# Hybrid MLA/FoX/dilated/NSA trunk: earlier fetch of the first even attention job's values on the sync queue, and Pool weight splits interleaved with the MLP sums of squares

A Trainium2 kernel in raw Bass, reviewed for correctness before it was run.

## The reference

~~~python
import math
import jax, jax.numpy as jnp
from jax import lax
import numpy as np
D_MODEL = 1024
BATCH = 1
SEQ = 1024
DEPTH = 2
HEAD_DIM = 64
BLOCK_Q = 128
NEG_INF = -1e30
RMS_EPS = 1e-6
MLA_HEADS = 8
MLA_NOPE_DIM = 64
MLA_ROPE_DIM = 32
MLA_V_DIM = 64
MLA_Q_RANK = 256
MLA_KV_RANK = 128
ROPE_THETA = 10000.0
FOX_HEADS = 8
DIL_GROUPS = ((128, 1), (512, 4), (2048, 16))
DIL_HEADS = 4
DIL_WIDTH = 3 * DIL_HEADS * HEAD_DIM
NSA_HEADS = 4
NSA_CMP_LEN = 32
NSA_CMP_STRIDE = 16
NSA_CMP_HIDDEN = 256
NSA_SEL_BLOCK = 64
NSA_TOPK = 16
NSA_WINDOW = 512
NSA_FORCE_SCORE = 1e9
T5_BUCKETS = 32
T5_MAX_DIST = 2048
T5_HEADS = 3 * DIL_HEADS + NSA_HEADS
D_FF = 4 * D_MODEL
PLE_DIM = 256
EVEN_IN_SIZES = (MLA_Q_RANK, MLA_KV_RANK, MLA_ROPE_DIM,
                 FOX_HEADS * HEAD_DIM, FOX_HEADS * HEAD_DIM, FOX_HEADS * HEAD_DIM, FOX_HEADS)
EVEN_IN_WIDTH = MLA_Q_RANK + MLA_KV_RANK + MLA_ROPE_DIM + 3 * FOX_HEADS * HEAD_DIM + FOX_HEADS
EVEN_OUT_WIDTH = MLA_HEADS * MLA_V_DIM + FOX_HEADS * HEAD_DIM
ODD_IN_SIZES = (DIL_WIDTH, DIL_WIDTH, DIL_WIDTH, NSA_HEADS * HEAD_DIM,
                HEAD_DIM, HEAD_DIM, HEAD_DIM, HEAD_DIM, HEAD_DIM, HEAD_DIM, NSA_HEADS * 3)
ODD_IN_WIDTH = 3 * DIL_WIDTH + NSA_HEADS * HEAD_DIM + 6 * HEAD_DIM + NSA_HEADS * 3
ODD_OUT_WIDTH = DIL_HEADS * HEAD_DIM + NSA_HEADS * HEAD_DIM
N_EVEN = (DEPTH + 1) // 2
N_ODD = DEPTH // 2
kernel_name = "hybrid_mla_fox_dilated_nsa_trunk"
def rms_norm(x, g):
    x32 = x.astype(jnp.float32)
    y = x32 * lax.rsqrt(jnp.mean(x32 * x32, axis=-1, keepdims=True) + RMS_EPS)
    return (y * g.astype(jnp.float32)).astype(x.dtype)
def split_cols(y, sizes):
    idx, acc = [], 0
    for s in sizes[:-1]:
        acc += s
        idx.append(acc)
    return jnp.split(y, idx, axis=-1)
def t5_bucket(dist):
    n = jnp.maximum(dist, 0)
    max_exact = T5_BUCKETS // 2
    ratio = jnp.log(jnp.maximum(n, 1).astype(jnp.float32) / max_exact) / math.log(T5_MAX_DIST / max_exact)
    large = jnp.minimum(max_exact + (ratio * (T5_BUCKETS - max_exact)).astype(jnp.int32), T5_BUCKETS - 1)
    return jnp.where(n < max_exact, n, large)
def apply_rope(x, cos, sin):
    x1, x2 = jnp.split(x, 2, axis=-1)
    return jnp.concatenate([x1 * cos - x2 * sin, x2 * cos + x1 * sin], axis=-1).astype(x.dtype)
def dense_causal_attention(q, k, v, scale, cum_log_forget=None):
    B, S, H, _ = q.shape
    Dv = v.shape[-1]
    s_pos = jnp.arange(S)
    cum_k = None if cum_log_forget is None else jnp.transpose(cum_log_forget, (0, 2, 1))
    def one_block(i):
        q0 = i * BLOCK_Q
        t = q0 + jnp.arange(BLOCK_Q)
        qb = lax.dynamic_slice_in_dim(q, q0, BLOCK_Q, axis=1)
        logits = jnp.einsum('bqhd,bkhd->bhqk', qb, k, preferred_element_type=jnp.float32) * scale
        if cum_k is not None:
            cq = lax.dynamic_slice_in_dim(cum_k, q0, BLOCK_Q, axis=2)
            logits = logits + cq[..., None] - cum_k[:, :, None, :]
        logits = jnp.where(s_pos[None, :] <= t[:, None], logits, NEG_INF)
        p = jax.nn.softmax(logits, axis=-1)
        return jnp.einsum('bhqk,bkhd->bqhd', p.astype(v.dtype), v)
    out = lax.map(one_block, jnp.arange(S // BLOCK_Q))
    return jnp.moveaxis(out, 0, 1).reshape(B, S, H, Dv)
def dilated_attention(q, k, v, bias_table):
    B, S, G, H, Dh = q.shape
    scale = Dh ** -0.5
    k_groups = [k[:, :, g] for g in range(G)]
    v_groups = [v[:, :, g] for g in range(G)]
    offsets, group_bias = [], []
    for g, (w, d) in enumerate(DIL_GROUPS):
        offs = d * jnp.arange(w // d + 1)
        offsets.append(offs)
        group_bias.append(bias_table[t5_bucket(offs), g * H:(g + 1) * H].T)
    def one_block(i):
        q0 = i * BLOCK_Q
        t = q0 + jnp.arange(BLOCK_Q)
        qb = lax.dynamic_slice_in_dim(q, q0, BLOCK_Q, axis=1)
        outs, lses = [], []
        for g in range(G):
            idx = t[:, None] - offsets[g][None, :]
            valid = idx >= 0
            idx = jnp.maximum(idx, 0)
            kg = k_groups[g][:, idx]
            vg = v_groups[g][:, idx]
            logits = jnp.einsum('bqhd,bqkhd->bhqk', qb[:, :, g], kg, preferred_element_type=jnp.float32) * scale
            logits = logits + group_bias[g][None, :, None, :].astype(jnp.float32)
            logits = jnp.where(valid[None, None], logits, NEG_INF)
            lse = jax.nn.logsumexp(logits, axis=-1)
            p = jnp.exp(logits - lse[..., None])
            outs.append(jnp.einsum('bhqk,bqkhd->bqhd', p.astype(v.dtype), vg))
            lses.append(lse)
        wts = jax.nn.softmax(jnp.stack(lses, axis=0), axis=0)
        return jnp.einsum('gbhq,gbqhd->bqhd', wts.astype(v.dtype), jnp.stack(outs, axis=0))
    out = lax.map(one_block, jnp.arange(S // BLOCK_Q))
    return jnp.moveaxis(out, 0, 1).reshape(B, S, H, Dh)
def nsa_attention(q, k_cmp_src, v_cmp_src, k_sel, v_sel, k_win, v_win, gates, bias_table,
                  cmp_pos_k, cmp_pos_v, w1_k, w2_k, w1_v, w2_v):
    B, S, H, Dh = q.shape
    scale = Dh ** -0.5
    n_cmp = (S - NSA_CMP_LEN) // NSA_CMP_STRIDE + 1
    n_sel = S // NSA_SEL_BLOCK
    topk = min(NSA_TOPK, n_sel)
    cmp_start = jnp.arange(n_cmp) * NSA_CMP_STRIDE
    blk_idx = cmp_start[:, None] + jnp.arange(NSA_CMP_LEN)[None, :]
    def compress(src, pos, w1, w2):
        blocks = src[:, blk_idx] + pos
        return jax.nn.gelu(blocks.reshape(B, n_cmp, NSA_CMP_LEN * Dh) @ w1) @ w2
    kc = compress(k_cmp_src, cmp_pos_k, w1_k, w2_k)
    vc = compress(v_cmp_src, cmp_pos_v, w1_v, w2_v)
    cmp_end = cmp_start + NSA_CMP_LEN - 1
    sel_start = jnp.arange(n_sel) * NSA_SEL_BLOCK
    overlap = ((cmp_start[:, None] < sel_start[None, :] + NSA_SEL_BLOCK) &
               (cmp_start[:, None] + NSA_CMP_LEN > sel_start[None, :])).astype(jnp.float32)
    k_win_pad = jnp.pad(k_win, ((0, 0), (NSA_WINDOW, 0), (0, 0)))
    v_win_pad = jnp.pad(v_win, ((0, 0), (NSA_WINDOW, 0), (0, 0)))
    win_len = BLOCK_Q + NSA_WINDOW
    gather_rows = jax.vmap(lambda a, i: a[i])
    def one_block(i):
        q0 = i * BLOCK_Q
        t = q0 + jnp.arange(BLOCK_Q)
        qb = lax.dynamic_slice_in_dim(q, q0, BLOCK_Q, axis=1)
        gb = lax.dynamic_slice_in_dim(gates, q0, BLOCK_Q, axis=1)
        c_mask = cmp_end[None, :] <= t[:, None]
        logits = jnp.einsum('bqhd,bnd->bhqn', qb, kc, preferred_element_type=jnp.float32) * scale
        p_cmp = jax.nn.softmax(jnp.where(c_mask, logits, NEG_INF), axis=-1) * c_mask
        o_cmp = jnp.einsum('bhqn,bnd->bqhd', p_cmp.astype(vc.dtype), vc)
        importance = jnp.einsum('bhqn,nj->bqj', p_cmp, overlap)
        tb = t // NSA_SEL_BLOCK
        j = jnp.arange(n_sel)
        forced = (j[None, :] == 0) | (j[None, :] == tb[:, None]) | (j[None, :] == tb[:, None] - 1)
        causal_blk = sel_start[None, :] <= t[:, None]
        score = jnp.where(forced, NSA_FORCE_SCORE, jnp.where(causal_blk, importance, -NSA_FORCE_SCORE))
        _, sel = lax.top_k(score, topk)
        tok = (sel[..., None] * NSA_SEL_BLOCK + jnp.arange(NSA_SEL_BLOCK)).reshape(B, BLOCK_Q, topk * NSA_SEL_BLOCK)
        ks = gather_rows(k_sel, tok)
        vs = gather_rows(v_sel, tok)
        dist = t[None, :, None] - tok
        logits = jnp.einsum('bqhd,bqkd->bhqk', qb, ks, preferred_element_type=jnp.float32) * scale
        logits = logits + jnp.moveaxis(bias_table[t5_bucket(dist)], -1, 1).astype(jnp.float32)
        logits = jnp.where((dist >= 0)[:, None], logits, NEG_INF)
        o_sel = jnp.einsum('bhqk,bqkd->bqhd', jax.nn.softmax(logits, axis=-1).astype(vs.dtype), vs)
        kw = lax.dynamic_slice_in_dim(k_win_pad, q0, win_len, axis=1)
        vw = lax.dynamic_slice_in_dim(v_win_pad, q0, win_len, axis=1)
        s = q0 - NSA_WINDOW + jnp.arange(win_len)
        dist_w = t[:, None] - s[None, :]
        w_mask = (dist_w >= 0) & (dist_w < NSA_WINDOW) & (s[None, :] >= 0)
        logits = jnp.einsum('bqhd,bkd->bhqk', qb, kw, preferred_element_type=jnp.float32) * scale
        logits = logits + jnp.transpose(bias_table[t5_bucket(dist_w)], (2, 0, 1))[None].astype(jnp.float32)
        logits = jnp.where(w_mask[None, None], logits, NEG_INF)
        o_win = jnp.einsum('bhqk,bkd->bqhd', jax.nn.softmax(logits, axis=-1).astype(vw.dtype), vw)
        return gb[..., 0:1] * o_cmp + gb[..., 1:2] * o_sel + gb[..., 2:3] * o_win
    out = lax.map(one_block, jnp.arange(S // BLOCK_Q))
    return jnp.moveaxis(out, 0, 1).reshape(B, S, H, Dh)
def even_mixer(hn, cos, sin, w_in, q_norm, w_uq, kv_norm, w_ukv, forget_bias, w_out):
    B, S, _ = hn.shape
    c_q, c_kv, k_r, fq, fk, fv, f_logit = split_cols(hn @ w_in, EVEN_IN_SIZES)
    q = (rms_norm(c_q, q_norm) @ w_uq).reshape(B, S, MLA_HEADS, MLA_NOPE_DIM + MLA_ROPE_DIM)
    q_nope, q_rope = jnp.split(q, [MLA_NOPE_DIM], axis=-1)
    q_rope = apply_rope(q_rope, cos[:, :, None], sin[:, :, None])
    kv = (rms_norm(c_kv, kv_norm) @ w_ukv).reshape(B, S, MLA_HEADS, MLA_NOPE_DIM + MLA_V_DIM)
    k_nope, v_mla = jnp.split(kv, [MLA_NOPE_DIM], axis=-1)
    k_r = apply_rope(k_r, cos, sin)
    q_mla = jnp.concatenate([q_nope, q_rope], axis=-1)
    k_mla = jnp.concatenate([k_nope, jnp.broadcast_to(k_r[:, :, None], (B, S, MLA_HEADS, MLA_ROPE_DIM))], axis=-1)
    o_mla = dense_causal_attention(q_mla, k_mla, v_mla, (MLA_NOPE_DIM + MLA_ROPE_DIM) ** -0.5)
    log_f = jax.nn.log_sigmoid((f_logit + forget_bias).astype(jnp.float32))
    cum = jnp.cumsum(log_f, axis=1)
    shp = (B, S, FOX_HEADS, HEAD_DIM)
    o_fox = dense_causal_attention(fq.reshape(shp), fk.reshape(shp), fv.reshape(shp), HEAD_DIM ** -0.5, cum)
    o = jnp.concatenate([o_mla.reshape(B, S, -1), o_fox.reshape(B, S, -1)], axis=-1)
    return o @ w_out
def odd_mixer(hn, t5_bias, w_in, cmp_pos_k, cmp_pos_v, cmp_w1_k, cmp_w2_k, cmp_w1_v, cmp_w2_v, w_out):
    B, S, _ = hn.shape
    (dq, dk, dv, nq, k_cmp_src, v_cmp_src, k_sel, v_sel, k_win, v_win,
     gate_logit) = split_cols(hn @ w_in, ODD_IN_SIZES)
    G = len(DIL_GROUPS)
    shp = (B, S, G, DIL_HEADS, HEAD_DIM)
    o_dil = dilated_attention(dq.reshape(shp), dk.reshape(shp), dv.reshape(shp), t5_bias[:, :G * DIL_HEADS])
    gates = jax.nn.sigmoid(gate_logit.reshape(B, S, NSA_HEADS, 3))
    o_nsa = nsa_attention(nq.reshape(B, S, NSA_HEADS, HEAD_DIM), k_cmp_src, v_cmp_src, k_sel, v_sel,
                          k_win, v_win, gates, t5_bias[:, G * DIL_HEADS:],
                          cmp_pos_k, cmp_pos_v, cmp_w1_k, cmp_w2_k, cmp_w1_v, cmp_w2_v)
    o = jnp.concatenate([o_dil.reshape(B, S, -1), o_nsa.reshape(B, S, -1)], axis=-1)
    return o @ w_out
def setup_inputs(seed: int = 0) -> dict:
    key = jax.random.key(seed)
    ks = iter(jax.random.split(key, 40))
    def dense(shape, fan_in):
        return jax.random.normal(next(ks), shape, jnp.float32) * fan_in ** -0.5
    def gain(shape):
        return 1.0 + 0.05 * jax.random.normal(next(ks), shape, jnp.float32)
    x = jax.random.normal(next(ks), (BATCH, SEQ, D_MODEL), jnp.float32)
    p = jax.random.normal(next(ks), (DEPTH, BATCH, SEQ, PLE_DIM), jnp.float32)
    offset = jax.random.randint(next(ks), (BATCH, 1), 0, 1024, jnp.int32)
    positions = offset + jnp.arange(SEQ, dtype=jnp.int32)[None, :]
    return {
        "x": x,
        "p": p,
        "positions": positions,
        "t5_bias": 0.5 * jax.random.normal(next(ks), (T5_BUCKETS, T5_HEADS), jnp.float32),
        "ev_w_in": dense((N_EVEN, D_MODEL, EVEN_IN_WIDTH), D_MODEL),
        "ev_q_norm": gain((N_EVEN, MLA_Q_RANK)),
        "ev_w_uq": dense((N_EVEN, MLA_Q_RANK, MLA_HEADS * (MLA_NOPE_DIM + MLA_ROPE_DIM)), MLA_Q_RANK),
        "ev_kv_norm": gain((N_EVEN, MLA_KV_RANK)),
        "ev_w_ukv": dense((N_EVEN, MLA_KV_RANK, MLA_HEADS * (MLA_NOPE_DIM + MLA_V_DIM)), MLA_KV_RANK),
        "ev_forget_bias": jax.random.uniform(next(ks), (N_EVEN, FOX_HEADS), jnp.float32, 2.0, 5.0),
        "ev_w_out": dense((N_EVEN, EVEN_OUT_WIDTH, D_MODEL), EVEN_OUT_WIDTH),
        "od_w_in": dense((N_ODD, D_MODEL, ODD_IN_WIDTH), D_MODEL),
        "od_cmp_pos_k": 0.1 * jax.random.normal(next(ks), (N_ODD, NSA_CMP_LEN, HEAD_DIM), jnp.float32),
        "od_cmp_pos_v": 0.1 * jax.random.normal(next(ks), (N_ODD, NSA_CMP_LEN, HEAD_DIM), jnp.float32),
        "od_cmp_w1_k": dense((N_ODD, NSA_CMP_LEN * HEAD_DIM, NSA_CMP_HIDDEN), NSA_CMP_LEN * HEAD_DIM),
        "od_cmp_w2_k": dense((N_ODD, NSA_CMP_HIDDEN, HEAD_DIM), NSA_CMP_HIDDEN),
        "od_cmp_w1_v": dense((N_ODD, NSA_CMP_LEN * HEAD_DIM, NSA_CMP_HIDDEN), NSA_CMP_LEN * HEAD_DIM),
        "od_cmp_w2_v": dense((N_ODD, NSA_CMP_HIDDEN, HEAD_DIM), NSA_CMP_HIDDEN),
        "od_w_out": dense((N_ODD, ODD_OUT_WIDTH, D_MODEL), ODD_OUT_WIDTH),
        "norm_mix_pre": gain((DEPTH, D_MODEL)),
        "norm_mix_post": gain((DEPTH, D_MODEL)),
        "norm_mlp_pre": gain((DEPTH, D_MODEL)),
        "norm_mlp_post": gain((DEPTH, D_MODEL)),
        "w_mlp_up": dense((DEPTH, D_MODEL, D_FF), D_MODEL),
        "w_mlp_down": dense((DEPTH, D_FF, D_MODEL), D_FF),
        "ple_norm": gain((DEPTH, D_MODEL)),
        "w_ple_gate": dense((DEPTH, D_MODEL, D_MODEL), D_MODEL),
        "w_ple_proj": dense((DEPTH, PLE_DIM, D_MODEL), PLE_DIM),
    }
def reference(x, p, positions, t5_bias, ev_w_in, ev_q_norm, ev_w_uq, ev_kv_norm, ev_w_ukv, ev_forget_bias,
              ev_w_out, od_w_in, od_cmp_pos_k, od_cmp_pos_v, od_cmp_w1_k, od_cmp_w2_k, od_cmp_w1_v, od_cmp_w2_v,
              od_w_out, norm_mix_pre, norm_mix_post, norm_mlp_pre, norm_mlp_post, w_mlp_up, w_mlp_down,
              ple_norm, w_ple_gate, w_ple_proj):
    inv_freq = ROPE_THETA ** (-jnp.arange(0, MLA_ROPE_DIM, 2, dtype=jnp.float32) / MLA_ROPE_DIM)
    angles = positions.astype(jnp.float32)[..., None] * inv_freq
    cos, sin = jnp.cos(angles), jnp.sin(angles)
    h = x
    for i in range(DEPTH):
        j = i // 2
        hn = rms_norm(h, norm_mix_pre[i])
        if i % 2 == 0:
            mix = even_mixer(hn, cos, sin, ev_w_in[j], ev_q_norm[j], ev_w_uq[j], ev_kv_norm[j], ev_w_ukv[j],
                             ev_forget_bias[j], ev_w_out[j])
        else:
            mix = odd_mixer(hn, t5_bias, od_w_in[j], od_cmp_pos_k[j], od_cmp_pos_v[j], od_cmp_w1_k[j],
                            od_cmp_w2_k[j], od_cmp_w1_v[j], od_cmp_w2_v[j], od_w_out[j])
        h = h + rms_norm(mix, norm_mix_post[i])
        hn = rms_norm(h, norm_mlp_pre[i])
        m = jnp.square(jax.nn.relu(hn @ w_mlp_up[i])) @ w_mlp_down[i]
        h = h + rms_norm(m, norm_mlp_post[i])
        gate = jax.nn.sigmoid(rms_norm(h, ple_norm[i]) @ w_ple_gate[i])
        h = h + gate * (p[i] @ w_ple_proj[i])
    return h
_drawn_inputs = setup_inputs
def setup_inputs(seed=0):
    import zlib
    import numpy as np
    out = dict(_drawn_inputs(seed))
    spreads = {}
    factors = {'ev_q_norm': 3.706, 'od_cmp_pos_k': 8.0, 'ple_norm': 7.672}
    for name, (base, spread) in spreads.items():
        noise = np.random.default_rng([zlib.crc32(name.encode()), seed]).standard_normal(out[name].shape)
        drawn = base * np.exp(spread * noise) if base else spread * noise
        out[name] = __import__('jax').numpy.asarray(drawn.astype(out[name].dtype))
    for name, factor in factors.items():
        out[name] = (out[name] * factor).astype(out[name].dtype)
    return out
~~~

## The kernel before

This version passed the check below.

Parts that the change does not touch are left out, as marked.

~~~python
import math
from contextlib import ExitStack
import numpy as np
import concourse.bass as bass
from concourse import mybir
F32 = mybir.dt.float32
F32R = mybir.dt.float32r
I32 = mybir.dt.int32
ALU = mybir.AluOpType
ACT = mybir.ActivationFunctionType
P = 128
S = 1024
D = 1024
DC = D // P
NB = S // P
HALF = 512
HD = 64
KB = 1024
EPS = 1e-6
NEG = -1e30
ISCALE = 8.0
MLA_SCALE = 96 ** -0.5
HID_GROUP = 4
N_GROUPS = 4 * D // P // HID_GROUP
N_CMP = 63
WIN_BLOCKS = 4
SEL_W, WIN_W, DIL_W, D16_W = S, (WIN_BLOCKS + 1) * P, 2 * P, P
BROW = {"sel": 0, "win": 1152, "d1": 1920, "d4": 2304, "d16": 2688}
BROW_N = 2944
# ... lines 30 to 58 left out
EXTRA = {"mlpa0": [("brow", 0), ("brow", 1), ("brow", 2)], "in1c": [("gt", 0)]}
GELU_STEPS = 6
BEHIND = 3
BESIDE = ("x", "h0", "g0", "h1", "g1")
T_SLOTS = 2
MERGE_STEPS = 8
POOL_STEPS = 10
ROPE_KEY_STEPS = 3
DVE_ANGLE = 10
DVE_FZ = 11
DVE_ALL = 17
ACT_RELEASES = {"gt", "uqn", "ukv", "ukt", "out", "ple", "brow"}
DVE_RELEASES = {"cq", "misc", "foxv", "foxs", "odd", "odds", "oddk", "dil", "up", "down", "gate", "uqr", "ukw", "ukt"}
LOW_RANK = {"uqn", "uqr", "ukt", "ukv", "ukw"}
SPLIT = {"foxs", "foxv", "odds", "oddk"}
STORED = {"odd"} | SPLIT
# ... lines 75 to 143 left out
DILATED = ("d1", "d4", "d16")
NSA = ("cmp", "sel", "win")
SMALL = DILATED + ("cmp",)
TURN_LAG, VALUE_LAG, DILATED_LAG = 2, 5, 3
EVEN_JOBS = [("fox", p) for p in range(4)] + [("mla", p) for p in range(4)]
ODD_JOBS = ([(k, p) for p in range(2) for k in DILATED] + [("cmp", 0), ("cmp", 1)]
            + [("sel", 0), ("win", 0), ("sel", 1), ("win", 1)])
UNIT_STEPS = (0, 0, 1, 1, 2, 2, 3, 4)
MERGE_PIECES = 22
MERGE_FROM = 15
UP_SLOTS = 8
SPLIT_STEPS = {0: (0, 1), 1: (2,), 2: (3,), 3: (4, 5), 4: (6,), 5: (7,)}
# ... lines 156 to 197 left out
def build_attention():
# ... lines 199 to 201 left out
    for name, plan in (("even", EVEN_JOBS), ("odd", ODD_JOBS)):
        ph = Phase()
        ph.name, ph.jobs, ph.tasks = name, [], []
        for kind, pair in plan:
# ... lines 206 to 209 left out
            if kind in ("sel", "win") and (kind, pair) != ("sel", 0):
                j.values = "kept" if pair else "spare"
            j.turned = earlier(lambda x: x.values in ("ring", "spare"))
            j.stacked = earlier(lambda x: x.kind not in DILATED and (kind != "sel" or x.kind != "cmp" or x.pair == 0))
            j.place = int(kind == "cmp" and pair == 1)
# ... lines 215 to 218 left out
            ph.jobs.append(j)
            n["load"][j.slot] += {"loaded": 3, "ring": 2, "spare": 2}.get(j.values, 0) * (kind not in DILATED)
            j.load, j.head, j.bias, j.raw, j.ops = n["load"][j.slot], [0, 0], [0, 0], [0, 0], [0, 0]
            for e in range(2):
# ... lines 223 to 286 left out
    def group(first, size, half=None, whole=False):
# ... lines 288 to 291 left out
        return groups[-1]
    for ph in phases.values():
        ts = ph.tasks
        ph.steps = []
        get = lambda k: ts[k] if 0 <= k < len(ts) else None
        merging = []
        for s in range(len(ts) + VALUE_LAG + 2 + MERGE_PIECES + 2 * NB):
            st = Phase()
            st.logits, st.turn, st.values, st.norm, st.out, st.start = get(s), get(s - TURN_LAG), None, None, None, None
            if st.logits and st.logits.first_of_head and st.logits.e == 0:
                st.start = st.logits.job
# ... lines 303 to 307 left out
            if ended and ended is ended.chunk.tasks[1] and (ended.e == 1 or ended.kind not in DILATED):
                st.values = ended.chunk
                if ended.chunk.closes:
                    st.norm = ended.chunk.half
# ... lines 312 to 330 left out
            st.spare = None
            if st.logits and st.logits.job.values == "spare" and st.logits.e == 0 and st.logits.i < 4:
                st.spare = st.logits.job
            if st.start and st.start.values == "ring":
                st.start.vgroups = [group(g, 4, whole=st.start.kind in DILATED) for g in range(2)]
            if st.turn:
# ... lines 337 to 345 left out
            ph.steps.append(st)
    for n, j in enumerate(x for x in jobs if x.values == "spare"):
        j.spared = n
    for t in tasks:
        t.pb_turned = tasks[t.pb_free].turned if t.pb_free >= 0 else 0
    for c in chunks:
        c.d = max([g.tr for t in c.tasks for g in t.groups])
    for ph in phases.values():
        end = Phase()
        end.tasks, end.chunks = ph.tasks[-1].no + 1, ph.jobs[-1].chunks[-1].no + 1
# ... lines 356 to 365 left out
def program(nc, ins, out):
# ... lines 367 to 369 left out
    with ctx:
# ... lines 371 to 373 left out
        def sem(name):
            return ctx.enter_context(nc.semaphore(name))
        H = sb("H", [P, DC, S], 0)
        XH = sb("XH", [P, DC, S], 32, F32R)
        XL = sb("XL", [P, DC, S], 64, F32R)
        XF = sb("XF", [P, DC, S], 64)
        UP = sb("UP", [P, UP_SLOTS, S], 64)
        UPR = sb("UPR", [P, UP_SLOTS, S], 64, F32R)
        HH = sb("HH", [P, HID_GROUP, S], 96, F32R)
        HL = sb("HL", [P, HID_GROUP, S], 112, F32R)
        PP = sb("PP", [P, DC, S], 96)
        M = sb("M", [P, DC, S], 128)
        T = sb("T", [P, 2, S], 160)
        HALVES = sb("HALVES", [P, 2, 2, S], 160, F32R)
        TL, QR = HALVES[:, 0], HALVES[:, 1]
        Q = sb("Q", [P, 2, S], 168)
        R = sb("R", [P, S], 176)
        RAW = sb("RAW", [P, 2, S], 180)
        WH = sb("WH", [P, 2, S], 188, F32R)
        WL = sb("WL", [P, 2, S], 196, F32R)
        CQ = sb("CQ", [P, 3, S], 96)
        CQH = sb("CQH", [P, 3, S], 0, F32R)
        CKVL = sb("CKVL", [P, 1, S], 12, F32R)
        CQL = sb("CQL", [P, 2, S], 16, F32R)
        MISC1 = sb("MISC", [P, 1, S], 132)
        MISC = MISC1[:, 0]
        CS = sb("CS", [P, S], 136)
        ANG = sb("ANG", [P, 3, S], 140)
        POS = sb("POS", [P, S], 152, I32)
        KR = sb("KR", [P, S], 156)
        COS = sb("COS", [P, S], 128)
        SIN = sb("SIN", [P, S], 144)
        KT = sb("KT", [P, S], 152)
        RC = sb("RC", [P, S], 148)
        PRAW = sb("PRAW", [P, 2, S], 48)
        X1H = sb("X1H", [P, DC, S], 128, F32R)
        X1L = sb("X1L", [P, DC, S], 96, F32R)
        PB = sb("PB", [P, 4, S], 0)
        PBS = sb("PBS", [P, 8, 256], 0)
        RV = sb("RV", [P, S], 24)
        BIAS = sb("BIAS", [P, 2, S], 16)
        SPREAD = [sb("SPREAD0", [P, HALF], 178), sb("SPREAD1", [P, HALF], 46)]
        RQ = sb("RQ", [P, S], 28)
        RK = sb("RK", [P, S], 76)
        QK = sb("QK", [P, 2, 4, S], 96, F32R)
        VS = sb("VS", [P, 2, NB, 2 * P], 128, F32R)
        PT = sb("PT", [P, 2, 2, 8, 256], 144, F32R)
        QH = [sb("QH0", [P, 2, S], 32, F32R), sb("QH1", [P, 2, S], 8, F32R)]
        QL = [sb("QL0", [P, 2, S], 64, F32R), sb("QL1", [P, 2, S], 16, F32R)]
        QF = [sb("QF0", [P, 2, S], 64), sb("QF1", [P, 2, S], 16)]
        BIASD = sb("BIASD", [P, 2, 2, 256], 28)
        PTC = sb("PTC", [HD, 2, 2, 256], 172, F32R)
        VF = sb("VF", [P, 2, NB, P], 40)
        PF = sb("PF", [P, 2, 3, 256], 72)
        CORR = sb("CORR", [P, HALF], 176)
        O = sb("O", [P, S], 92)
        DU = [sb("DU0", [P, 3, S], 160), sb("DU1", [P, 3, S], 48)]
        DW = sb("DW", [P, 3, S], 80)
        ZS = sb("ZS", [P, 3, 2, 2, NB], 60)
        ZD = sb("ZD", [P, 3, 2, NB], 60.375)
        ZW = sb("ZW", [P, 3, 2, NB], 60.5625)
        ZM = sb("ZM", [P, 2, NB], 60.75)
        ZL = sb("ZL", [P, 2, NB], 60.8125)
        CMPMASK = sb("CMPMASK", [P, NB * HD], 92)
        CMPX = sb("CMPX", [P, 2, S + 32], 32)
        CBF = sb("CBF", [P, 2, 16, HD], 41)
        HIDF = sb("HIDF", [P, 2, 2, HD], 49)
        HIDT = sb("HIDT", [P, 2, 2, HD], 50)
        HIDU = sb("HIDU", [P, 2, 2, HD], 51)
        W2K = sb("W2K", [P, 2, P], 52)
        W2V = sb("W2V", [P, 2, HD], 53)
        POSC = sb("POSC", [P, 16, 2], 54)
        GTT = sb("GTT", [12, S], 55)
        W1 = sb("W1", [P, 8, S], 0)
        BRS = sb("BRS", [16, BROW_N], 108)
        ONEHOT = sb("ONEHOT", [33, BROW_N], 96)
        o = 204.0
        IDENT = sb("IDENT", [P, P], o)
        ONES = sb("ONES", [P, P], o + 0.5)
        IDR = sb("IDR", [P, P], o + 1, F32R)
        MKR = sb("MKR", [P, P], o + 1.5, F32R)
        GAINS = sb("GAINS", [P, 10, DC], o + 2)
        QKVG = sb("QKVG", [P, 3], o + 2.3125)
        CONST = sb("CONST", [P, 8], o + 2.34375)
        NML = sb("NML", [P, 2, 32], o + 3.5)
        NM, L = NML[:, 0], NML[:, 1]
        PICK = sb("PICK", [P, 2], o + 2.375)
        RL = sb("RL", [P, 16], o + 2.5)
        GT = sb("GT", [P, NB, 12], o + 2.625)
        KCH = sb("KCH", [P, HD], o + 3, F32R)
        KCL = sb("KCL", [P, HD], o + 3.25, F32R)
        VCS = sb("VCS", [HD, 2 * P], o + 1, F32R)
        T5 = sb("T5", [33, 16], o + 3.75)
        RT = sb("RT", [P, NB], o + 3.8125)
        ps = lambda name, shape: ctx.enter_context(nc.psum_tensor(name, shape, F32))
        ACC = ps("ACC", [P, 2, S])
        TR = ps("TR", [P, 2, HALF])
        OP = ps("OP", [P, 2, HALF])
        dram = lambda name, shape: nc.dram_tensor(name, shape, F32, kind="Internal").ap()
# ... lines 473 to 501 left out
        s_evD = sem("s_evD")
        s_store = [sem("s_store0"), sem("s_store1")]
        s_hi = sem("s_hi")
        s_lo = sem("s_lo")
# ... lines 506 to 508 left out
        s_hid = sem("s_hid")
        s_rope = sem("s_rope")
        s_sq = sem("s_sq")
        s_sqs = sem("s_sqs")
# ... lines 513 to 593 left out
        N_CONST = 4
        block = ctx.enter_context(nc.Block())
        rounds = [("x", 8), ("cq", 2), ("ckv", 1), ("m0", 2), ("h0", 8), ("n0", 2), ("g0", 8), ("x1", 8),
                  ("m1", 2), ("h1", 8), ("n1", 2), ("g1", 8)]
        summed = {"m0": 0, "n0": 6, "m1": 12, "n1": 18}
        SUM = T[:, 1]
        PART = T[:, 0, 0:HALF]
# ... lines 601 to 611 left out
        GAIN = {"x": 0, "x1": 1, "m0": 2, "m1": 3, "h0": 4, "h1": 5, "n0": 6, "n1": 7, "g0": 8, "g1": 9}
        applies, x0 = {}, 0
        for name, n in (("x", 8), ("cq", 3), ("h0", 8), ("g0", 8), ("x1", 8), ("h1", 8), ("g1", 8)):
            applies[name] = x0
            x0 += n
        resids = {"m0": 0, "n0": 8, "ga0": 16, "m1": 24, "n1": 32, "ga1": 40}
        tcount = {"m0": 0, "n0": 8, "m1": 16, "n1": 24}
        EVEN, ODD = phases["even"].end, phases["odd"].end
        segs_first = {n: segs[g].iters[0][0] for n, g in
                      {"x": "in0a", "h0": "mlpa0", "g0": "gate0", "x1": "in1p", "h1": "mlpa1", "g1": "gate1"}.items()}
        seg_end = {n: s.iters[-1][-1].tiles_end for n, s in segs.items()}
        dilated = [j for j in phases["odd"].jobs if j.kind in DILATED]
        mix = segs["mix"].iters[0]
# ... lines 625 to 656 left out
        def rows_of_head(e):
            return slice(e * HD, (e + 1) * HD)
        def value_halves(x):
            x = x.rearrange("p b (x f) -> p b x f", f=HD)
# ... lines 661 to 689 left out
        def _(sp):
            def weights(name, units_of=slice(None)):
                seg = segs[name]
                def body(it):
                    for pos in range(len(seg.iters[0]))[units_of]:
                        us = [row[pos] for row in seg.iters]
                        slot = us[0].no % 2
# ... lines 697 to 708 left out
            def head_loads(j, e):
# ... lines 710 to 714 left out
                for r in range(2 if j.kind != "cmp" else 0):
                    for half in range(2):
# ... lines 717 to 720 left out
                        load(QK[rows_of_head(r), e, 2 + half].bitcast(F32), src, s_head[e])
            def values_in(j):
                if j.no > 1:
                    sp.wait_ge(s_pv, j.free)
# ... lines 725 to 730 left out
            def attention(name):
# ... lines 732 to 755 left out
                    sp.wait_ge(s_zw, 16 * (p + 1))
                    wait(sp, s_pm, POOL_STEPS * p)
                    for g in range(3):
                        for e in range(2):
                            load(DW[rows_of_head(e), g], z_weights[p, g, e:e + 1].to_broadcast([HD, S]), s_dw)
                if name == "odd":
                    for n in range(6):
                        if n < 4:
                            weights("mix", slice(3 * n + 3, 3 * n + 4))
                        if n:
                            sums_out(dilated[n - 1])
                            if dilated[n - 1].kind == "d16":
                                sums_in(dilated[n - 1])
                            if n < 5:
                                dilated_bias(dilated[n + 1])
                        if n < 4:
                            weights("mix", slice(3 * n + 4, 3 * n + 6))
                        if n == 3:
                            weights_in(dilated[2])
                last_bias = None
                for j in ph.jobs:
                    if j.kind in DILATED:
                        last_bias = j
                        continue
                    before = j.before if j is not ph.jobs[0] else None
                    if j.kind == "mla" and j.pair == 0:
                        up_stored(sp)
                    if j.values == "loaded":
                        values_in(j)
                    elif j.values:
                        if j.values != "kept" and j.turned:
                            if j.turned.values == "spare":
                                sp.wait_ge(s_vt, 2 * j.turned.spared + 2)
                            else:
                                sp.wait_ge(s_tr, j.turned.vgroups[-1].tr)
                        if j.values != "kept":
                            for e in range(2):
                                load(RV[rows_of_head(e)], y_v[0 if j.kind == "sel" else 1], s_load[j.slot])
                    for e in range(2):
                        if j.kind == "mla":
                            wait(sp, s_ops, j.ops[e] - 4)
                            load(RQ[0:64], y_qn[j.pair, rows_of_head(e)], s_mq)
                            r0 = (2 * j.pair + e) % 4 * 32
                            load(RQ[64:96], y_qr[j.pair // 2, r0:r0 + 32], s_mq)
                            load(RK[0:64], y_kn[j.pair, rows_of_head(e)], s_mq)
                            load(RK[64:96], y_kr, s_mq)
                            if before.kind == "fox" and e == 0:
                                sp.wait_ge(s_ttr, before.tasks[NB - 1].no + 1)
                                load(BIAS[:, 0], ins["mlamask"], s_mask)
                            continue
                        if before:
                            if j.kind == "cmp":
                                sp.wait_ge(s_tile, seg_end["mix"])
                            else:
                                sp.wait_ge(s_qk, j.stacked.tasks[NB * e + NB - 1].no + 1)
# ... lines 811 to 835 left out
            def p_load(l):
                sp.wait_ge(s_tile, segs[f"mlpz{l}"].iters[0][HID_GROUP - 1].tiles_end)
                sp.dma_start(PRAW[:], ins["pT"][l].rearrange("c p s -> p c s")).then_inc(s_pload, 16)
            weights("in0a", slice(0, 1))
            sp.dma_start(GAINS[:], ins["gains"]).then_inc(s_gain, 16)
            load_h(sp, 0)
            load_h(sp, 1)
            weights("in0a", slice(1, 2))
            load_h(sp, 2)
            load_h(sp, 3)
            for dst, key in ((CONST, "const"), (IDENT, "ident"), (QKVG, "qkvg")):
                sp.dma_start(dst[:], ins[key]).then_inc(s_const, 16)
            sp.dma_start(KR[:, 0:P], ins["mask"]).then_inc(s_const, 16)
            sp.dma_start(T5[0:32, :], ins["t5"]).then_inc(s_t5, 16)
            sp.dma_start(POS[:], bass.AP(ins["positions"].tensor, 0, [[0, P], [1, S]])).then_inc(s_pos, 16)
            weights("in0a", slice(2, None))
            weights("in0p")
            weights("in0d")
            weights("in0b")
            sp.wait_ge(s_dve, DVE_ALL)
            for g in range(4):
                load(COS[32 * g:32 * g + 32], CS[0:32], s_cs)
                load(SIN[32 * g:32 * g + 32], CS[32:64], s_cs)
            weights("in0c")
            t = segs["in0b"].iters[0][0].tiles[0]
            sp.wait_ge(s_store[t.pair], 16 * t.store[t.pair])
            sp.wait_ge(s_x, applies["cq"] + 3)
            job = phases["even"].jobs[0]
            for e in range(2):
                head_loads(job, e)
            weights("up0")
            sp.wait_ge(s_tile, segs["up0"].iters[0][1].tiles_end)
            sp.wait_ge(s_misc, 32)
            for e in range(2):
                load(BIAS[:, e], y_f[e:e + 1].to_broadcast([P, S]), s_bias[e])
            for t in segs["up0"].iters[0][2].tiles[0:4]:
                sp.wait_ge(s_evA, t.act)
                sp.wait_ge(s_evD, t.dve)
                for hl, x in enumerate((UPR[:, up_slot[t] % UP_SLOTS].bitcast(F32), up_buffer(t, 1))):
                    sp.dma_start(y_mlav[hl, :, 2 * t.idx:2 * t.idx + 2].rearrange("p b f -> p (b f)"), x)\
                        .then_inc(s_up[(up_slot[t] + hl) % UP_SLOTS], 16)
            sp.wait_ge(s_rope, ROPE_KEY_STEPS + 2)
            for k in range(2):
                sp.wait_ge(s_store[k], 16 * tiles[seg_end["in0c"] - 1].store[k])
            attention("even")
            weights("out0", slice(0, 2))
            sp.wait_ge(s_tile, segs["out0"].iters[0][0].tiles_end)
            sp.dma_start(ONEHOT[:], ins["onehot"]).then_inc(s_t5, 16)
            weights("out0", slice(2, None))
            for name in ("mlpa0", "mlp0", "mlpz0"):
                weights(name)
            p_load(0)
            weights("ple0")
            weights("gate0")
            weights("in1p")
            sp.wait_ge(s_tile, seg_end["gate0"])
            sp.dma_start(POSC[:], ins["posc"]).then_inc(s_cl, 16)
            sp.dma_start(W2K[:], ins["w2k"]).then_inc(s_cl, 16)
            sp.dma_start(W2V[:], ins["w2v"]).then_inc(s_cl, 16)
            sp.wait_ge(s_hsp, 16 * DC)
            sp.wait_ge(s_x, applies["x1"] + DC)
            sp.wait_ge(s_sq, squares["x1"] + DC)
            for which in range(2):
                sp.dma_start(W1[:, 4 * which:4 * which + 4], ins["w1"][which]).then_inc(s_w1, 16)
            weights("in1q", slice(0, 1))
            for t in (u.tiles[0] for u in segs["in1p"].iters[0][0:2]):
                sp.wait_ge(s_store[t.pair], 16 * t.store[t.pair])
            for which in range(2):
                src = y_odd[6, 64 * which:64 * which + 64]
                sp.dma_start(CMPX[0:64, which, 0:S], src).then_inc(s_cl, 16)
                sp.dma_start(CMPX[64:128, which, 0:S - 1], src[:, 1:S]).then_inc(s_cl, 16)
            sp.dma_start(GTT[:], y_odd[7, 0:12]).then_inc(s_cl, 16)
            weights("in1q", slice(1, None))
            weights("in1c")
            sp.wait_ge(s_bd, 16 * 6)
# ... lines 911 to 913 left out
            sp.dma_start(CMPMASK[:], ins["cmpmask"]).then_inc(s_bd, 16)
            weights("mix", slice(0, 3))
            last = tiles[seg_end["in1q"] - 1]
            sp.wait_ge(s_store[0], 16 * last.store[0])
            sp.wait_ge(s_store[1], 16 * last.store[1])
            sp.wait_ge(s_vst, 32)
            attention("odd")
# ... lines 921 to 923 left out
            p_load(1)
            weights("ple1")
            weights("gate1")
            store_out("ga1")
        @block.gpsimd
        def _(pool):
# ... lines 930 to 932 left out
            pool.wait_ge(s_ones, 2)
            def weights(name, after=None, units_of=slice(None)):
                seg = segs[name]
                def body(it):
                    for pos in range(len(seg.iters[0]))[units_of]:
                        us = [row[pos] for row in seg.iters]
                        slot = us[0].no % 2
# ... lines 940 to 950 left out
                run(pool, seg.n, body)
            def sum_squares(name, chunks):
                n = summed[name]
                for c in chunks:
# ... lines 955 to 959 left out
            def attention(name, out):
# ... lines 961 to 969 left out
                def split_head(j, e, pieces):
                    for piece in pieces:
                        part, half, low = piece // 4, piece // 2 % 2, piece % 2
                        raw, cols = (RQ, RK)[part], slice(half * HALF, (half + 1) * HALF)
                        hi, lo = QK[:, e, 2 * part, cols], QK[:, e, 2 * part + 1, cols]
                        if piece == 0:
# ... lines 976 to 982 left out
                def outputs(h):
                    j = h.job
                    if j.kind in DILATED or j.kind == "cmp" or h.e == 0:
                        return
                    cols = slice(h.h * HALF, (h.h + 1) * HALF)
                    xh, xl = XH[:, j.chunk, cols], XL[:, j.chunk, cols]
                    total = XF[:, j.chunk, cols]
# ... lines 990 to 1007 left out
                def merged(p, h):
                    cols, n = slice(h * HALF, (h + 1) * HALF), 2 * p + h + 1
                    pool.wait_ge(s_pm, 5 * n)
                    nc.gpsimd.tensor_copy(XH[:, p, cols], DU[p][:, 0, cols]).then_inc(s_px, 1)
# ... lines 1012 to 1014 left out
                def merge(j, k):
# ... lines 1016 to 1023 left out
                    m = n + 5 * h
                    cols = slice(h * HALF, (h + 1) * HALF)
                    u = DU[p][:, 0, cols]
                    if k == 0:
# ... lines 1028 to 1042 left out
                for st in ph.steps:
                    if st.ended is not None and st.ended + 2 < len(mix):
                        split_unit(mix[st.ended + 2])
                    if st.logits is ph.tasks[-5]:
                        weights(out, units_of=slice(0, 2))
                    if st.split:
                        split_head(*st.split)
# ... lines 1050 to 1055 left out
                    if st.out:
                        outputs(st.out)
                    for j, k in st.merge:
                        merge(j, k)
            weights("in0a", units_of=slice(0, 2))
            pool.wait_ge(s_const, 16 * N_CONST)
            nc.gpsimd.tensor_copy(IDR[:], IDENT[:]).then_inc(s_ones, 1)
            nc.gpsimd.tensor_copy(MKR[:], KR[:, 0:P]).then_inc(s_ones, 1)
            nc.gpsimd.tensor_tensor(PICK[:], IDENT[:, 0:64:32], IDENT[:, 64:128:32], ALU.add).then_inc(s_pick, 1)
            weights("in0a", units_of=slice(2, None))
            for name in ("in0p", "in0d", "in0b", "in0c", "up0"):
                weights(name)
            last = tiles[seg_end["up0"] - 1]
            pool.wait_ge(s_evD, last.dve)
            pool.wait_ge(s_misc, 32)
            pool.wait_ge(s_split, segs["up0"].iters[0][-1].no + 1)
            nc.gpsimd.memset(RQ[96:128], 0.0).then_inc(s_ones, 1)
            pool.wait_ge(s_ones, 5)
            up_stored(pool)
            nc.gpsimd.memset(RK[96:128], 0.0).then_inc(s_ones, 1)
            pool.wait_ge(s_ones, 6)
            attention("even", "out0")
            weights("out0", lambda pos: sum_squares("m0", range(pos - 2, pos - 1)), slice(2, None))
            sum_squares("m0", range(6, 7))
            for name in ("mlpa0", "mlp0"):
                weights(name)
            weights("mlpz0", lambda pos: sum_squares("n0", range(2 * pos - 12, 2 * pos - 10)))
            sum_squares("n0", range(4, 7))
            weights("ple0")
            weights("gate0")
            weights("in1p")
            pool.wait_ge(s_tile, seg_end["gate0"])
            pool.wait_ge(s_split, segs["in1p"].iters[0][-1].no + 1)
            nc.gpsimd.memset(CMPX[0:64, :, S:S + 32], 0.0).then_inc(s_cz, 1)
            pool.wait_ge(s_cz, 1)
            nc.gpsimd.memset(CMPX[64:128, :, S - 1:S + 32], 0.0).then_inc(s_cz, 1)
            pool.wait_ge(s_cz, 2)
            for name in ("in1q", "in1c"):
                weights(name)
            attention("odd", "out1")
            weights("out1", lambda pos: sum_squares("m1", range(2 * pos - 4, 2 * pos - 2)), slice(2, None))
            sum_squares("m1", range(4, 7))
            for name in ("mlpa1", "mlp1"):
                weights(name)
            weights("mlpz1", lambda pos: sum_squares("n1", range(2 * pos - 12, 2 * pos - 10)))
            sum_squares("n1", range(4, 7))
            weights("ple1")
            weights("gate1")
        @block.tensor
        def _(pe):
            def operands(src):
                return {"x": (XH, XL), "hid": (HH, HL), "cq": (CQH[:, 0:2], CQL),
                        "ckv": (CQH[:, 2:3], CKVL), "p": (XH[:, 6:8], XL[:, 6:8]),
                        "x1": (X1H, X1L)}[src]
            def evacuated(ts, it):
                for s, what in ((s_evA, "act"), (s_evD, "dve")):
                    vals = [tiles[t.no - t.back].released()[what] if t.no > 1 else 0 for t in ts]
                    need(pe, s, vals, it)
            def three_pass(acc, k0, kn, ws, wl_, xh, xl, first, last):
                mm = None
                for k in range(k0, kn):
                    for w, x in ((ws, xh), (ws, xl), (wl_, xh)):
                        for h in range(2):
                            mm = nc.tensor.matmul(acc[:, h * HALF:(h + 1) * HALF], w(k), x[:, k, h * HALF:(h + 1) * HALF],
                                                  start=first and k == k0 and w is ws and x is xh,
                                                  stop=last and k == kn - 1 and w is wl_)
                return mm
            def compress():
                pe.wait_ge(s_w1, 16 * 2)
                pe.wait_ge(s_cb, 1)
                pe.wait_ge(s_ln, rnd["x1"][0] + 1)
                for which, acc in ((0, OP), (1, TR)):
                    for c in range(2):
                        for m in range(16):
# ... lines 1130 to 1199 left out
            def by_tokens():
# ... lines 1201 to 1203 left out
                tr.then_inc(s_rtt, 1)
                us = segs["in0c"].iters[0]
                for n, u in enumerate(us):
                    slot, ts = u.no % 2, us[n | 1].tiles
# ... lines 1208 to 1293 left out
            def attention(name):
# ... lines 1295 to 1318 left out
                def logits(t):
# ... lines 1320 to 1336 left out
                    wait(pe, s_ttr, t.acc_free)
                    if t.job.values == "spare" and e == 0 and t.i in (4, 5):
                        pe.wait_ge(s_vl, 2 * t.job.spared + 2)
                    elif t.job.spare and e == 0 and t.i == 4:
# ... lines 1341 to 1363 left out
                def turn(t):
                    pe.wait_ge(s_exp, t.no + 1)
                    w = HD if t.kind == "cmp" else P
                    for g in t.groups:
# ... lines 1368 to 1372 left out
                        tr.then_inc(s_tr, 1)
                def values(c):
                    j, col = c.job, c.c % 2 * 256
                    pe.wait_ge(s_ptD, c.d)
                    if j.values == "spare" and c is j.chunks[0]:
                        pe.wait_ge(s_vl, 2 * j.spared + 2)
                    elif j.values == "loaded" and c is j.chunks[0]:
                        pe.wait_ge(s_load[j.slot], 16 * j.load)
                    if c.opens and name == "odd" and c.job is dilated[0]:
# ... lines 1382 to 1421 left out
                def project(u, k):
                    t, slot = u.tiles[0], u.no % 2
                    n = mix.index(u)
                    def passes(halves):
                        for m, (w, x) in enumerate(((WH, X1H), (WH, X1L), (WL, X1H))):
                            for h in halves:
                                cols = slice(h * HALF, (h + 1) * HALF)
                                mm = nc.tensor.matmul(ACC[:, t.pair, cols], w[:, slot, k * P:(k + 1) * P], x[:, k, cols],
                                                      start=k == 0 and m == 0, stop=k == DC - 1 and m == 2)
# ... lines 1431 to 1445 left out
                for st in ph.steps:
# ... lines 1447 to 1450 left out
                    if st.logits is ph.tasks[0] and name == "even":
                        last = tiles[seg_end["up0"] - 1]
                        pe.wait_ge(s_evA, last.act)
                        pe.wait_ge(s_evD, last.dve)
                        pe.wait_ge(s_ln, 3)
                    if st.logits:
                        logits(st.logits)
                    if st.values:
                        values(st.values)
                    if st.norm and st.norm.spare:
                        turn_spread(st.norm)
# ... lines 1462 to 1541 left out
            weights("in1c", keys_of_blocks)
            last = tiles[seg_end["in1c"] - 1]
            pe.wait_ge(s_evD, last.dve)
            pe.wait_ge(s_evA, last.act)
# ... lines 1546 to 1549 left out
        def _(act):
# ... lines 1551 to 1596 left out
            up_kinds = ("uqn", "uqr", "ukv", "ukw", "ukt")
            def store(ts, it):
                t = ts[0]
                if t.kind == "dil":
# ... lines 1601 to 1603 left out
                if t.kind in up_kinds:
# ... lines 1605 to 1618 left out
                    elif t.kind == "uqr":
                        act.wait_ge(s_rope, ROPE_KEY_STEPS + t.idx // 2 + 1)
                    else:
                        act.wait_ge(s_evD, t.dve)
# ... lines 1623 to 1628 left out
                if t.kind in SPLIT:
                    nc.scalar.activation(QR[:, t.pair], TL[:, t.pair].bitcast(F32), ACT.Copy).then_inc(s_hi, 1)
                    need(act, s_lo, [x.split for x in ts], it)
                    if t.kind == "foxv":
                        g = t.idx % 2
                        act.dma_start(y_foxv[t.idx // 2, :, :, 4 * g:4 * g + 4].rearrange("h p b f -> p h (b f)"),
                                      HALVES[:, :, t.pair].bitcast(F32)).then_inc(s_store[t.pair], 16)
                        return
                    y = y_foxs if t.kind == "foxs" else y_odds
                    act.dma_start(y[bass.ds(at(t.idx, step, it), 1)].rearrange("o h p s -> p (o h) s"),
                                  HALVES[:, :, t.pair].bitcast(F32)).then_inc(s_store[t.pair], 16)
                    return
                act.dma_start(y_odd[bass.ds(at(t.idx, step, it), 1)].rearrange("o p s -> (o p) s"),
                              QR[:, t.pair].bitcast(F32)).then_inc(s_store[t.pair], 16)
            def mlp(ts, it):
                t = ts[0]
# ... lines 1645 to 1651 left out
            def attention(name):
# ... lines 1653 to 1700 left out
                for st in ph.steps:
                    if name == "odd" and st.logits and st.logits is dilated[0].tasks[8]:
                        last = tiles[seg_end["in1q"] - 1]
                        for k in range(2):
                            act.wait_ge(s_store[k], 16 * last.store[k])
                        act.wait_ge(s_vst, 32)
                    if st.out:
# ... lines 1708 to 1710 left out
                    if st.turn is ph.tasks[0] and name == "even":
                        for k in range(2):
                            act.wait_ge(s_store[k], 16 * tiles[seg_end["in0c"] - 1].store[k])
                        act.wait_ge(s_misc, 32)
                        act.wait_ge(s_rope, ROPE_KEY_STEPS + 2)
                    if st.turn:
                        turned(st.turn)
# ... lines 1718 to 1764 left out
            tile_loop("in0d", store)
            act.wait_ge(s_rope, ROPE_KEY_STEPS)
            act.dma_start(y_kr, KR[0:32]).then_inc(s_misc, 16)
            act.wait_ge(s_dve, DVE_ALL)
# ... lines 1769 to 1774 left out
            def layer_end(l):
# ... lines 1776 to 1814 left out
                def stream(c):
# ... lines 1816 to 1818 left out
                    if c == 6:
                        act.wait_ge(s_tile, seg_end[f"ple{l}"])
                    high(f"g{l}", c, XH)
                    square(f"g{l}", c, H[:, c])
# ... lines 1823 to 1864 left out
        def _(dve):
            V_ = nc.vector
# ... lines 1867 to 1879 left out
            def residual(name, then):
                inverse_rms(name)
                if name[0] == "m":
                    dve.wait_ge(s_evA, tiles[seg_end[f"out{name[1]}"] - 1].act)
                for c in range(8):
                    t0 = tcount[name] + c
# ... lines 1886 to 1980 left out
            def rotate(ts, it):
# ... lines 1982 to 1994 left out
                if t.idx % 2 == 0:
# ... lines 1996 to 1998 left out
                    return
                dve.wait_ge(s_rope, ROPE_KEY_STEPS + t.idx // 2)
                V_.tensor_tensor(KT[:], room(t), SIN[:], ALU.mult).then_inc(s_evD, 1)
                dve.wait_ge(s_evD, t.dve)
                V_.tensor_tensor(up_buffer(t), up_buffer(t), KT[:], ALU.add).then_inc(s_rope, 1)
            def attention(name):
                ph = phases[name]
# ... lines 2006 to 2211 left out
            dve.wait_ge(s_ones, 4)
            V_.tensor_tensor(KT[0:32], MISC[32:64], CS[32:64], ALU.mult).then_inc(s_rope, 1)
            V_.tensor_tensor(KR[0:32], MISC[0:32], CS[0:32], ALU.mult).then_inc(s_rope, 1)
            dve.wait_ge(s_rope, 2)
            V_.tensor_tensor(KR[0:32], KR[0:32], KT[0:32], ALU.add).then_inc(s_rope, 1)
            tile_loop("in0b", projection)
            dve.wait_ge(s_rtt, 1)
# ... lines 2219 to 2411 left out
def kernel(**inputs):
# ... lines 2413 to 2416 left out
    ins = {k: nc.dram_tensor(f"in_{k}", v.shape, mybir.dt.from_np(v.dtype), kind="ExternalInput").ap()
           for k, v in arrays.items()}
    out = nc.dram_tensor("out", (DC, P, S), F32, kind="ExternalOutput").ap()
# ... lines 2420 to 2424 left out
~~~

## The change

The change takes the first FoX job's value loads out of the even attention loop and issues them before the MLA value stores, so that they no longer queue behind the evacuation of the MLA value tiles. The waits on the rope steps and on the in0c stores move up with them, and the loop is told to skip the load for job 0. On Pool, the first `ple` weight unit is split before the last sum-of-squares chunk of `n0` and `n1`, so that TensorE finds weights ready sooner.

~~~diff
--- before.py
+++ after.py
@@ -779,9 +779,9 @@
                         continue
                     before = j.before if j is not ph.jobs[0] else None
                     if j.kind == "mla" and j.pair == 0:
                         up_stored(sp)
-                    if j.values == "loaded":
+                    if j.values == "loaded" and j.no:
                         values_in(j)
                     elif j.values:
                         if j.values != "kept" and j.turned:
                             if j.turned.values == "spare":
@@ -867,17 +867,18 @@
             sp.wait_ge(s_tile, segs["up0"].iters[0][1].tiles_end)
             sp.wait_ge(s_misc, 32)
             for e in range(2):
                 load(BIAS[:, e], y_f[e:e + 1].to_broadcast([P, S]), s_bias[e])
+            sp.wait_ge(s_rope, ROPE_KEY_STEPS + 2)
+            for k in range(2):
+                sp.wait_ge(s_store[k], 16 * tiles[seg_end["in0c"] - 1].store[k])
+            values_in(job)
             for t in segs["up0"].iters[0][2].tiles[0:4]:
                 sp.wait_ge(s_evA, t.act)
                 sp.wait_ge(s_evD, t.dve)
                 for hl, x in enumerate((UPR[:, up_slot[t] % UP_SLOTS].bitcast(F32), up_buffer(t, 1))):
                     sp.dma_start(y_mlav[hl, :, 2 * t.idx:2 * t.idx + 2].rearrange("p b f -> p (b f)"), x)\
                         .then_inc(s_up[(up_slot[t] + hl) % UP_SLOTS], 16)
-            sp.wait_ge(s_rope, ROPE_KEY_STEPS + 2)
-            for k in range(2):
-                sp.wait_ge(s_store[k], 16 * tiles[seg_end["in0c"] - 1].store[k])
             attention("even")
             weights("out0", slice(0, 2))
             sp.wait_ge(s_tile, segs["out0"].iters[0][0].tiles_end)
             sp.dma_start(ONEHOT[:], ins["onehot"]).then_inc(s_t5, 16)
@@ -1079,10 +1080,12 @@
             sum_squares("m0", range(6, 7))
             for name in ("mlpa0", "mlp0"):
                 weights(name)
             weights("mlpz0", lambda pos: sum_squares("n0", range(2 * pos - 12, 2 * pos - 10)))
-            sum_squares("n0", range(4, 7))
-            weights("ple0")
+            sum_squares("n0", range(4, 6))
+            weights("ple0", units_of=slice(0, 1))
+            sum_squares("n0", range(6, 7))
+            weights("ple0", units_of=slice(1, None))
             weights("gate0")
             weights("in1p")
             pool.wait_ge(s_tile, seg_end["gate0"])
             pool.wait_ge(s_split, segs["in1p"].iters[0][-1].no + 1)
@@ -1097,10 +1100,12 @@
             sum_squares("m1", range(4, 7))
             for name in ("mlpa1", "mlp1"):
                 weights(name)
             weights("mlpz1", lambda pos: sum_squares("n1", range(2 * pos - 12, 2 * pos - 10)))
-            sum_squares("n1", range(4, 7))
-            weights("ple1")
+            sum_squares("n1", range(4, 6))
+            weights("ple1", units_of=slice(0, 1))
+            sum_squares("n1", range(6, 7))
+            weights("ple1", units_of=slice(1, None))
             weights("gate1")
         @block.tensor
         def _(pe):
             def operands(src):
~~~

## The check

The check is the build for the chip, then a run in the instruction-level simulator with its race detector on. The run must end, and the outputs must be finite and agree with the reference within bounds. The ways it can end:

A. it passes
B. a data race: two accesses to the same memory (SBUF, PSUM or DRAM) that nothing orders, a PSUM bank conflict among them
C. a semaphore race: a wait that different increments can meet, or an increment or clear that is not ordered with a wait and can change what the wait sees
D. deadlock or hang: instructions wait on each other for ever, whether the build finds the cycle, the simulator stops, or the run times out
E. NaN or inf turns up in an output or on the way
F. wrong values: finite, but they differ from the reference by more than the check allows
G. a read of memory that was never written or still holds another tile's data, or an access out of bounds
H. the build refuses the kernel: no space, an operand or instruction that the hardware rules do not allow, or a check of the builder such as low-precision accumulation
I. the chip stops the program with an error

## The review, before the run

**Least trusted: the guard in SP's job loop.** The old pair was `if j.values == "loaded": values_in(j)` and `elif j.values:`. The new first test is `if j.values == "loaded" and j.no:`.

- `values_in` waits only for `j.no > 1`, and `VS` and `s_load` have two slots, so numbering starts at 0 and the first FoX job has `j.no == 0`.
- For that job the first test is now false, but `j.values` is still the non-empty string "loaded". Control enters `elif j.values:`, the branch meant for "ring", "spare" and "kept".
- There `j.turned` should be empty, since no earlier job is ring or spare. `j.values != "kept"` holds, so SP issues two copies of `load(RV[rows_of_head(e)], y_v[0 if j.kind == "sel" else 1], s_load[j.slot])`.

The job is not skipped. It issues two loads that belong to the odd layer.

**`s_load[0]`, counted.**
- The plan adds 3 loads for a "loaded" job, so TensorE's first `pe.wait_ge(s_load[j.slot], 16 * j.load)` waits for 48.
- The early `values_in(job)` supplies 48. The stray pair adds 32 on the same semaphore.
- Nothing makes SP wait for TensorE's 48 before issuing the pair. Five increments of 16 are therefore unordered against that wait, and two `RV` completions could stand in for two value loads. The Trainium skill's DMA page says that completion is not FIFO per issuing engine.
- If slots alternate, job 2 waits for 96 while the count is already 80 before its own loads. One of its three loads would release TensorE onto a half-filled `VS` slot. Every later wait on this slot is 32 short, through the odd layer too.

**What the stray pair touches.**
- Source: `y_v` feeds the sel/win jobs, and the visible waits on its stores (`s_vst`, 32) guard the odd attention. It is unwritten in layer 0, so the copy brings never-written DRAM into SBUF. A simulator that refuses this at the DMA would report it before the semaphore.
- Destination: `RV` is at 24–28 KiB, the place of `H` chunk 6. The earlier readers of `H` are ordered by `s_x` at `applies["cq"] + 3`. No "loaded" job reads `RV`, so NaN should stay there unread. The later reload of `H` may not be ordered after this write.

**Early `values_in(job)` itself: closed.**
- Slot 0 of `VS` (128–136) covers `COS` and `MISC`. The last `COS` use precedes `s_rope` at `ROPE_KEY_STEPS + 2`, and `s_misc` at 32 was awaited just above.
- Slot 0 of `VF`, if loaded, covers part of `XH`. Its in0 matmuls finish before the in0c stores that SP awaits.
- `y_foxv` is complete after the two `s_store` waits, which moved up together with the load.

**Deadlock from the moved waits: unlikely.** The last rope tiles appear to be in unit 1 of `up0`, and the MLA value tiles are `iters[0][2].tiles[0:4]`. Rotation should not need `UP` slots that the delayed stores release. The in0c stores come before `up0` in Activation's order.

**Pool reordering: looks safe.** Chunks 4, 5 and 6 are still each summed once, in order. Slices `0:1` and `1:None` cover all `ple` units, provided the segment has one iteration. Two-chunk contraction suggests two units of four tiles. Unit 0 needs only a weight slot that an earlier unit has released.

**Numerics, shapes, dtypes.** No arithmetic changes. If the run went on, wrong values could come only from a job reading values too early.

The first semaphore report should come at TensorE's wait for 48 or at the stray increments, whichever is later. The `VS` overlap in job 2 comes after that. The main competitor is the read of unwritten `y_v`.

Chances: A 0.03, B 0.13, C 0.47, D 0.03, E 0.10, F 0.03, G 0.18, H 0.02, I 0.01.

Forecast: C

## The result

The version produced NaN or inf.

~~~text
NonfiniteError: y_v has 65536 nan elements, 100%
~~~

## The repair

A later version passed the same check. Against the failing version:

~~~diff
--- before.py
+++ after.py
@@ -774,19 +774,21 @@
                             weights_in(dilated[2])
                 last_bias = None
                 for j in ph.jobs:
                     if j.kind in DILATED:
                         last_bias = j
                         continue
                     before = j.before if j is not ph.jobs[0] else None
                     if j.kind == "mla" and j.pair == 0:
                         up_stored(sp)
-                    if j.values == "loaded" and j.no:
+                    if j.no == 0:
+                        pass
+                    elif j.values == "loaded":
                         values_in(j)
                     elif j.values:
                         if j.values != "kept" and j.turned:
                             if j.turned.values == "spare":
                                 sp.wait_ge(s_vt, 2 * j.turned.spared + 2)
                             else:
                                 sp.wait_ge(s_tr, j.turned.vgroups[-1].tr)
                         if j.values != "kept":
                             for e in range(2):
~~~

## Why

**The fault.** The first value load was issued early, and the loop was then meant to leave job 0 alone. The edit that was to do this is the guard:

`if j.values == "loaded" and j.no:`
`    values_in(j)`
`elif j.values:`

For the first FoX job `j.no` is 0, so the first test is false. But `j.values` is still the string "loaded", which is true, so control falls into the `elif`. Before the change, "loaded" never reached that branch; it was for "ring", "spare" and "kept". The job's load is not skipped. It is replaced by a different one.

Inside the branch `j.values != "kept"` holds, so SP issues, for e = 0 and 1:

`load(RV[rows_of_head(e)], y_v[0 if j.kind == "sel" else 1], s_load[j.slot])`

The kind is "fox", so the source is `y_v[1]`. The visible waits that appear to guard stores into `y_v` are those on `s_vst` at 32: SP's, just before `attention("odd")`, and Activation's inside its odd attention. In the even layer nothing has filled this DRAM tensor, and the simulator gives never-written memory the value NaN.

**The arithmetic of the message.** `rows_of_head(e)` spans `HD` = 64 partitions and `RV` has `S` = 1024 columns. One such load reads 64 × 1024 = 65536 elements. The tool reports "y_v has 65536 nan elements, 100%": exactly one load's source, all of it unwritten. The message names `y_v`, the source, so no instruction had to use the copy in `RV`.

**A second consequence, not run.** Both loads also raise `s_load[j.slot]`. `values_in` already supplies the planned three loads, 48; the stray pair brings it to 80. Later waits on that slot would then be met 32 too early. The run stopped on the NaN, so whether the race detector would object is not shown.

**The repair.** It touches only the guard:

`if j.no == 0:`
`    pass`
`elif j.values == "loaded":`

Job 0 now takes neither branch. The read of `y_v` in the even layer is gone, and with it the 32 surplus increments. Every other loaded job calls `values_in(j)` as in the first version. This cures the fault and does not merely quiet the check: the wrong transfer no longer exists, and the job still gets its values from the early `values_in(job)`.

Nothing else in the change had to be altered. The early `values_in(job)`, the moved waits on `s_rope` and `s_store`, and Pool's new order of `sum_squares` and `weights("ple0")` / `weights("ple1")` all remain in the version that passed.

**Not settled.** The declaration of `y_v`, the stores into it and the body of `load` are among the lines left out. That the tensor was unwritten follows from the 100% NaN and from the repair, not from a printed store. Which of the two loads raised the error is not shown either.

## On a chip

By the code, a chip would copy whatever bytes `y_v` held into `RV`, which no visible line of a "loaded" job reads, so the NaN itself belongs to the simulator's fill. The 32 surplus counts on `s_load` could do real harm: later waits on that slot could pass before the values have landed, the same outcome as the hazard of shared DMA semaphores that the Trainium skill's page "DMA: Bandwidth & Descriptors" describes. This was not run on a chip.

## The review in hindsight

The review found the cause exactly: the failed `j.no` test, the fall into `elif j.values:`, the stray pair from `y_v`, and the count of 80 against 48. It chose C where the result was E.

The step that went wrong is the weight given to "The first semaphore report should come at TensorE's wait for 48 or at the stray increments, whichever is later." The review had already written "A simulator that refuses this at the DMA would report it before the semaphore", but did not let that order decide between two symptoms of one fault. The stray DMA reads its source before its completion can raise `s_load`. So a report tied to the stray increments, or to something later still, comes after the read of `y_v`.

TensorE's wait for 48 is also far off in code order. It stands in `values(c)` behind `pe.wait_ge(s_ptD, c.d)`, which follows the logits and turns of that chunk, and the first logits themselves wait for the last `up0` tile. SP's visible waits before the loop ask only for `up0` tiles and earlier work.

The review also reasoned that the NaN "should stay there unread". That lowers the chance of E only if a consumer is needed. The check covers NaN on the way, and the DMA's own read of its source was enough. It did name this read as the main competitor, but gave E 0.10 and G 0.18 against 0.47 for C.

## What to carry to other kernels

When a condition is added to the first arm of an `if`/`elif` chain in order to skip a case, follow that case into the later arms: a looser test such as `elif j.values:` may catch it and issue another transfer. When one load is moved out of a loop, list what the loop still issues for that trip and recount its semaphore. Where one fault has several symptoms, order them by when the machine meets them: a DMA's read of unwritten DRAM comes before its semaphore has the full completion count.
